# A change to a kernel

A Trainium2 kernel in Tile for eight cores. Each change is traced through the code before it is run; then its result is given, and at the end why.

## The inputs

From the reference program:

~~~python
D_MODEL = 2048
BATCH = 1
SEQ = 256
DEPTH = 1
CHUNK = 64
BLOCK_Q = 128
FOX_HEADS = 8
FOX_HEAD_DIM = 128
FOX_WIDTH = FOX_HEADS * FOX_HEAD_DIM
RET_HEADS = 8
RET_QK_DIM = 128
RET_V_DIM = 128
RET_QK_WIDTH = RET_HEADS * RET_QK_DIM
RET_V_WIDTH = RET_HEADS * RET_V_DIM
N_BRANCHES = 2
MEM_TOKENS = 256
MEM_HEADS = 4
MEM_HEAD_DIM = 128
MEM_WIDTH = MEM_HEADS * MEM_HEAD_DIM
PEER_HEADS = 8
PEER_NKEYS = 128
PEER_QUERY_DIM = 256
PEER_TOPK = 16
N_EXPERTS = PEER_NKEYS * PEER_NKEYS
PEER_TOKEN_BLOCK = 128
ROPE_BASE = 10000.0
EPS = 1e-6
IN_SPLIT_SIZES = (FOX_WIDTH, FOX_WIDTH, FOX_WIDTH, FOX_HEADS, RET_QK_WIDTH, RET_QK_WIDTH, RET_V_WIDTH, RET_V_WIDTH, N_BRANCHES * D_MODEL)
N_IN = sum(IN_SPLIT_SIZES)
kernel_name = 'hybrid_fox_retention_peer_block'
_drawn_inputs = setup_float32
def setup_float32(seed: int = 0) -> dict:
    key = jax.random.key(0)
    ks = jax.random.split(key, 24)
    f32 = jnp.float32
    L = DEPTH
    def nrm(k, shape, scale):
        return jax.random.normal(k, shape, f32) * scale
    def gain(k, n):
        return 1.0 + 0.02 * jax.random.normal(k, (L, n), f32)
    return {
        'x': nrm(ks[0], (BATCH, SEQ, D_MODEL), 1.0),
        'mem': nrm(ks[1], (BATCH, MEM_TOKENS, D_MODEL), 1.0),
        'ln_mix_g': gain(ks[2], D_MODEL),
        'w_in': nrm(ks[3], (L, D_MODEL, N_IN), D_MODEL ** -0.5),
        'b_forget': jax.random.uniform(ks[4], (L, FOX_HEADS), f32, 1.0, 6.0),
        'fox_q_norm_g': gain(ks[5], FOX_HEAD_DIM),
        'fox_k_norm_g': gain(ks[6], FOX_HEAD_DIM),
        'ret_norm_g': gain(ks[7], RET_V_WIDTH),
        'w_fox_up': nrm(ks[8], (L, FOX_WIDTH, D_MODEL), FOX_WIDTH ** -0.5),
        'w_ret_up': nrm(ks[9], (L, RET_V_WIDTH, D_MODEL), RET_V_WIDTH ** -0.5),
        'w_out': nrm(ks[10], (L, D_MODEL, D_MODEL), D_MODEL ** -0.5),
        'ln_mem_g': gain(ks[11], D_MODEL),
        'mem_norm_g': gain(ks[12], D_MODEL),
        'w_mq': nrm(ks[13], (L, D_MODEL, MEM_WIDTH), D_MODEL ** -0.5),
        'w_mkv': nrm(ks[14], (L, D_MODEL, 2 * MEM_WIDTH), D_MODEL ** -0.5),
        'mem_q_norm_g': gain(ks[15], MEM_HEAD_DIM),
        'mem_k_norm_g': gain(ks[16], MEM_HEAD_DIM),
        'w_mo': nrm(ks[17], (L, MEM_WIDTH, D_MODEL), MEM_WIDTH ** -0.5),
        'ln_ffn_g': gain(ks[18], D_MODEL),
        'w_peer_q': nrm(ks[19], (L, D_MODEL, PEER_HEADS * PEER_QUERY_DIM), D_MODEL ** -0.5),
        'peer_sub_keys': nrm(ks[20], (L, PEER_HEADS, 2, PEER_NKEYS, PEER_QUERY_DIM // 2), (PEER_QUERY_DIM // 2) ** -0.5),
        'peer_u': nrm(ks[21], (L, N_EXPERTS, D_MODEL), D_MODEL ** -0.5),
        'peer_v': nrm(ks[22], (L, N_EXPERTS, D_MODEL), 0.5),
    }
def setup_float32(seed=0):
    import zlib
    import numpy as np
    out = dict(_drawn_inputs(seed))
    spreads = {}
    factors = {'fox_q_norm_g': 3.803,
     'fox_k_norm_g': 4.058,
     'ret_norm_g': 2.78,
     'ln_mem_g': 5.513,
     'mem_norm_g': 4.335,
     'mem_q_norm_g': 5.488,
     'mem_k_norm_g': 4.537,
     'ln_ffn_g': 6.226}
    for name, (base, spread) in spreads.items():
        noise = np.random.default_rng([zlib.crc32(name.encode()), seed]).standard_normal(out[name].shape)
        drawn = base * np.exp(spread * noise) if base else spread * noise
        out[name] = jnp.asarray(drawn.astype(out[name].dtype))
    for name, factor in factors.items():
        out[name] = (out[name] * factor).astype(out[name].dtype)
    return out
def setup_inputs():
    return {k: jnp.asarray(v).astype(jnp.bfloat16) for k, v in setup_float32(0).items()}
~~~

## The kernel

This version passes the check below. Parts that the changes do not touch are left out, as marked.

~~~python
import math
import numpy as np
import concourse.bass as bass
from concourse import mybir
from concourse.masks import make_identity
BF = mybir.dt.bfloat16
F16 = mybir.dt.float16
F32 = mybir.dt.float32
U32 = mybir.dt.uint32
AF = mybir.ActivationFunctionType
OP = mybir.AluOpType
AX = mybir.AxisListType
ALL = ("core_a", "core_b", "hbm")
RG = [list(range(8))]
EPS = 1e-6
NEG = -1e30
def input_shard_spec():
    return {
        "w_fox_up": (None, None, ALL),
        "w_ret_up": (None, None, ALL),
        "w_out": (None, None, ALL),
        "w_mo": (None, None, ALL),
# ... lines 23 to 35 left out
def _tables():
# ... lines 37 to 54 left out
    for c in range(8):
        hs[c, :, c % 2] = 128.0 * EPS / 2048.0
    return cs.astype(np.float16), dec.astype(np.float16), sel, hs
def kernel(tc, ins, outs):
    nc = tc.nc
    V, S, G, T = nc.vector, nc.scalar, nc.gpsimd, nc.tensor
    pid = nc.partition_id()
    cs_np, dec_np, sel_np, hs_np = _tables()
    cs_d = nc.inline_tensor(cs_np, name="cs_tab")
# ... lines 64 to 66 left out
    ET = mybir.EngineType
# ... lines 68 to 74 left out
    ):
        def B(shape, dt=BF):
            return blk.tile(shape, dt, name="b", tag="b")
        def PS(shape, dt=F32):
            return pp.tile(shape, dt, name="p", tag="p")
        def O(shape, dt, name):
            return one.tile(shape, dt, name=name)
        def AG(shape, dt, name):
            return big.tile(shape, dt, name=name, tag="ag")
        def F2(shape, dt=F32):
            return rot.tile(shape, dt, name="f2", tag="f2", bufs=5)
        def F1(shape, dt=F32):
            return rot.tile(shape, dt, name="f1", tag="f1", bufs=10)
        def bc(ap, shape):
            return ap.to_broadcast(shape)
        class Exchange:
            def __init__(self, outs_, marks=None):
                self.marks, self.waited = marks, 0
                self.outs = [o if isinstance(o, bass.AP) else o[:] for o in outs_]
                self.cm = tc.collective(replica_groups=RG, shared_outs=self.outs, sems=len(outs_))
                self.cc = self.cm.__enter__()
                self.inc = []
            def send(self, src, **kw):
                j = len(self.inc)
                self.inc.append(self.cc.remote_dma_broadcast_einops(self.outs[j], src, remote_sem=self.cc.sems[j], **kw))
                if j + 1 in (self.marks or [len(self.outs)]):
                    while self.waited <= j:
                        w = self.waited
                        self.cc.wait_inc(self.cc.sems[w], self.inc[w], acquire=[self.outs[w]])
                        self.waited += 1
                if j + 1 == len(self.outs):
                    self.cm.__exit__(None, None, None)
        GATHER = dict(repeat="R p f -> S p R f")
        ROWS = dict(repeat="R p f -> S (R p) f")
# ... lines 109 to 111 left out
        def after_sends():
            gate_on[0] = G.memset(tick[:], 0.0)
        def load(dst, src):
            d = nc.sync.dma_start(dst, src)
            if gate_on[0] is not None:
                tc.add_manual_dep(d.ins, gate_on[0].ins.name, mybir.DependencyInfo(
                    mybir.DependencyClass.Sync, mybir.DependencyReason.DATA), reason="paced load")
                gate_on[0] = None
            return d
        HT = 128
# ... lines 122 to 136 left out
        o1 += [scr[:, x, h] for x in range(2) for h in range(2)]
        ex = Exchange(o1, marks=range(1, len(o1) + 1))
        S.preload_act_table_set("natural_log_exp_and_others")
        vt0 = O([16, 128], BF, "vt0")
        S.dma_start(vt0[:], ins["ln_mix_g"][0, :].rearrange("(k p) -> k p", p=128))
        NV = 11
# ... lines 143 to 149 left out
        bfg = O([128, 1], BF, "bfg")
        S.dma_start(bfg[:], bc(ins["b_forget"][0:1, 0:1], [128, 1]))
        xb = [B([128, 2048]) for _ in range(2)]
        for t in range(2):
            load(xb[t][:], ins["x"][0, 128 * t:128 * t + 128, :])
        w_in = ins["w_in"]
        def wrows(ap, halves=(0, 1)):
            ts_ = []
            for h in halves:
                t = B([128, 8, 256])
                load(t[:], ap(1024 * h).rearrange("(k p) n -> p k n", p=128))
                ts_.append(t)
            return ts_
        FF, GL = 3072, 7176
        off_a = pid * 896 + (pid // 4) * 8
        off_b = pid * 896 + ((pid + 5) // 8) * 8 + 384
        wA, wB = [], []
        for q in range(4):
            for ws, off, n in ((wA, off_a, 384), (wB, off_b, 512)):
                t = B([128, 4, n])
                load(t[:], w_in[0, 512 * q:512 * q + 512, bass.ds(off, n)].rearrange("(k p) n -> p k n", p=128))
                ws.append(t)
        def gate_half(br, h):
            t = B([128, 8, 256])
            load(t[:], w_in[0, 1024 * h:1024 * h + 1024, bass.ds(pid * 256 + GL + 2048 * br, 256)]
                 .rearrange("(k p) n -> p k n", p=128))
            return t
        w_g1 = [gate_half(1, 0)]
        w_ff = O([128, 16], BF, "w_ff")
        load(w_ff[:], w_in[0, :, bass.ds(pid + FF, 1)].rearrange("(k p) n -> p (k n)", p=128))
        w_g1.append(gate_half(1, 1))
        cst = F1([128, 2, 256], F16)
        load(cst[:], cs_d[:, :, :])
        dec = O([128, 384], F16, "dec")
        load(dec[:], dec_d[bass.ds(pid, 1), :, :].rearrange("o p f -> p (o f)"))
        def up_w(nm):
            t = B([128, 8, 256])
            load(t[:], ins[nm][0].rearrange("(k p) n -> p k n", p=128))
            return t
        idf = O([128, 128], F32, "idf")
        make_identity(nc, idf[:])
        idb = O([128, 128], BF, "idb")
        V.tensor_copy(idb[:], idf[:])
        idh = O([128, 128], F16, "idh")
        V.tensor_copy(idh[:], idf[:])
        ones = O([128, 128], BF, "ones")
        G.memset(ones[:], 1.0)
        epsc = O([128, 3], F32, "epsc")
        G.memset(epsc[:, 0:1], EPS)
        G.memset(epsc[:, 1:2], 128.0 * EPS * EPS)
        G.memset(epsc[:, 2:3], 0.0)
        tri = O([128, 256], BF, "tri")
        G.memset(tri[:], 1.0)
        G.affine_select(out=tri[:, 0:128], in_=tri[:, 0:128], compare_op=OP.is_ge, fill=0.0, base=0,
                        pattern=[[1, 128]], channel_multiplier=-1)
        negm = O([128, 128], BF, "negm")
        G.memset(negm[:], 0.0)
        G.affine_select(out=negm[:], in_=negm[:], compare_op=OP.is_ge, fill=NEG, base=0,
                        pattern=[[-1, 128]], channel_multiplier=1)
        swp = O([128, 128], F16, "swp")
        V.tensor_copy(swp[:, 0:64], idf[:, 64:128])
        V.tensor_copy(swp[:, 64:128], idf[:, 0:64])
        c8 = O([8, 128], F32, "c8")
        G.memset(c8[:], 1.0 / 2048.0)
        c8e = O([8, 1], F32, "c8e")
        G.memset(c8e[:], 128.0 * EPS / 2048.0)
        hsel = O([128, 128], F16, "hsel")
        G.memset(hsel[:], 0.0)
        for l in range(2):
            G.affine_select(out=hsel[:].rearrange("p (h a) -> p h a", a=16), in_=hsel[:].rearrange("p (h a) -> p h a", a=16),
                            compare_op=OP.not_equal, fill=1.0, base=-8 * l, pattern=[[-1, 8], [0, 16]], channel_multiplier=1)
        part = B([128, 8, 256], F16)
        G.memset(part[:], 0.0)
        iota = O([128, 128], F16, "iota")
        G.iota(iota[:], [[1, 128]], base=0, channel_multiplier=0, allow_small_or_imprecise_dtypes=True)
        p0 = PS([128, 16], BF)
        T.transpose(p0[:], vt0[:], idb[0:16, 0:16])
        g_mix = O([128, 16], F32, "g_mix")
        V.tensor_copy(g_mix[:], p0[:])
        def xp_unit(src, gain, res, t, h, kb=8):
            pt = PS([128, 8, 128], BF)
            for k in range(8):
                m = T.transpose(pt[:, k, :], src[t][:, 1024 * h + 128 * k:1024 * h + 128 * k + 128], idb[:])
            V.tensor_tensor(res[h][:, :, 128 * t:128 * t + 128], pt[:],
                            bc(gain[:, 8 * h:8 * h + 8].unsqueeze(2), [128, 8, 128]), OP.mult)
            return m
        def sumsq(src, nm):
            ssq = O([128, 2], F32, nm + "_ssq")
            for t in range(2):
                junk = B([128, 2048])
                S.activation(junk[:], src[t][:], AF.Square, accum_out=ssq[:, t:t + 1])
            return ssq
        def rowstats(ssq, nm):
            R = O([128, 2], F32, nm + "_R")
            V.tensor_scalar(R[:], ssq[:], 1.0 / 2048.0, EPS, OP.mult, OP.add)
            ln = O([128, 2], F32, nm + "_ln")
            S.activation(ln[:], R[:], AF.Ln)
            rs = O([128, 2], F32, nm + "_rs")
            S.activation(rs[:], ln[:], AF.Exp, scale=-0.5)
            pR = PS([128, 256])
            for t in range(2):
                T.matmul(pR[:, 128 * t:128 * t + 128], bc(R[:, t:t + 1], [128, 128]), idf[:], start=True, stop=True)
            eR = F1([128, 256])
            V.tensor_scalar(eR[:], pR[:], 128.0 * EPS, None, OP.mult)
            return rs, eR, pR
        def kx(a, k):
            return a[k // 8][:, k % 8, :]
        def projT(ps, w, act):
            for k in range(16):
                r = T.matmul(ps, w(k), kx(act, k), start=k == 0, stop=k == 15)
            return r
        def projN(ps, w, act, t):
            for k in range(16):
                T.matmul(ps, kx(act, k)[:, 128 * t:128 * t + 128], w(k), start=k == 0, stop=k == 15)
        def col(w):
            return lambda k: w[:, k, :]
        def rsqrt(dst, src, scale=1.0, bias=None):
            l = rot.tile(list(dst.shape), F32, name="rsl", tag="rsl%d" % math.prod(dst.shape[1:]),
                         bufs=1 if math.prod(dst.shape[1:]) > 256 else 2)
            S.activation(l[:], src, AF.Ln, scale=scale, bias=epsc[:, 2:3] if bias is None else bias)
            S.activation(dst, l[:], AF.Exp, scale=-0.5)
        xg = [B([128, 8, 256], F16) for _ in range(2)]
        for t in range(2):
            for h in range(2):
                xp_unit(xb, g_mix, xg, t, h)
        ssq = sumsq(xb, "x")
        p_w = [PS([128, 2, 256]) for _ in range(4)]
        def proj_quad(q):
            for j in range(7):
                for k in range(4):
                    w = wA[q][:, k, 128 * j:128 * j + 128] if j < 3 else wB[q][:, k, 128 * j - 384:128 * j - 256]
                    T.matmul(p_w[j // 2][:, j % 2, :], w, kx(xg, 4 * q + k), start=q + k + j % 2 == 0,
                             stop=q + k == 6 and (j % 2 == 1 or j == 6))
        proj_quad(0)
        proj_quad(1)
        pv = PS([128, NV], BF)
        T.transpose(pv[:], vt[:], idb[0:NV, 0:NV])
        rstd, eR, pR = rowstats(ssq, "x")
        lnb = F1([128, 256])
        S.activation(lnb[:], pR[:], AF.Ln)
        rstd_b = O([128, 256], F32, "rstd_b")
        S.activation(rstd_b[:], lnb[:], AF.Exp, scale=-0.5)
        vT = O([128, NV], F32, "vT")
        V.tensor_copy(vT[:], pv[:])
        V.tensor_scalar(vT[:, 1:2], vT[:, 1:2], math.sqrt(128.0), None, OP.mult)
        g_fq, g_fk, g_ret, g_mq, g_mk = (vT[:, j:j + 1] for j in range(5))
        g_memn, g_lm, g_ffn = vT[:, 5:7], vT[:, 7:9], vT[:, 9:11]
        proj_quad(2)
        proj_quad(3)
        for j in range(7):
            (S.copy if j // 2 % 2 else V.tensor_copy)(part[:, bass.ds((pid * 7 + j) % 8, 1), :], p_w[j // 2][:, j % 2:j % 2 + 1, :])
        ex.send(part[:], **A2A)
        after_sends()
        w_g0 = [gate_half(0, h) for h in range(2)]
        w_ru = up_w("w_ret_up")
        w_fu = up_w("w_fox_up")
        mo_ = F1([128, 2, 256], BF)
        load(mo_[:], ins["mem"][0].rearrange("(t p) n -> p t n", p=128))
        w_mk = F2([128, 2, 512], BF)
        load(w_mk[:], ins["w_mkv"][0, :, 0:512].rearrange("(k p) n -> p k n", p=128))
        w_mv = F2([128, 2, 512], BF)
        load(w_mv[:], ins["w_mkv"][0, :, 512:1024].rearrange("(k p) n -> p k n", p=128))
        def head(j):
            return rx[:, bass.ds((pid + j + 1) // 8 + j, 1), :].rearrange("p o t -> p (o t)")
        p_ff = PS([128, 2])
        for t in range(2):
            projN(p_ff[:, t:t + 1], lambda k: w_ff[:, k:k + 1], xg, t)
        zf = O([128, 2], F32, "zf")
        V.tensor_tensor(zf[:], p_ff[:], rstd[:], OP.mult)
        bff = O([128, 1], F32, "bff")
        V.tensor_copy(bff[:], bfg[:])
        V.tensor_scalar(zf[:], zf[:], bff[:, 0:1], None, OP.add)
        az = O([128, 2], F32, "az")
        S.activation(az[:], zf[:], AF.Abs)
        S.activation(az[:], az[:], AF.Exp, scale=-1.0)
        S.activation(az[:], az[:], AF.Ln, bias=1.0)
        nlf = O([128, 2], F32, "nlf")
        V.tensor_scalar(nlf[:], zf[:], -1.0, 0.0, OP.mult, OP.max)
        V.tensor_tensor(nlf[:], nlf[:], az[:], OP.add)
        nh = O([128, 2, 2], F16, "nh")
        V.tensor_copy(nh[:, 0, :], nlf[:])
        V.tensor_tensor(nh[:, 1, :], nlf[:], nh[:, 0, :], OP.subtract)
        rqk16 = O([128, 2, 256], F16, "rqk16")
        def rot_in(j):
            q16 = F1([128, 256], F16)
            V.tensor_tensor(q16[:], head(3 + j), rstd_b[:], OP.mult)
            return q16
        def rot_out(j, q16):
            p_rr = PS([128, 256])
            T.matmul(p_rr[:], swp[:], q16[:], start=True, stop=True)
            t1 = F1([128, 256])
            G.tensor_tensor(t1[:], q16[:], cst[:, 0, :], OP.mult)
            t2 = F1([128, 256])
            V.tensor_tensor(t2[:], p_rr[:], cst[:, 1, :], OP.mult)
            V.tensor_tensor(rqk16[:, j, :], t1[:], t2[:], OP.add)
        def softmax(p_s, out16, nm):
            mx = O([128, 1], F32, nm + "_mx")
            V.reduce_max(mx[:], p_s, axis=AX.X)
            V.tensor_scalar(mx[:], mx[:], -1.0, None, OP.mult)
            z = O([128, 1], F32, nm + "_z")
            S.activation(out16, p_s, AF.Exp, bias=mx[:, 0:1], accum_out=z[:])
            V.reciprocal(z[:], z[:])
            V.tensor_scalar(out16, out16, z[:, 0:1], None, OP.mult)
        P16 = O([128, 384], F16, "P16")
        def fox_logits(t):
            n = 128 * (t + 1)
            p_s = PS([128, n])
            T.matmul(p_s[:], qkn[:, 0, 128 * t:128 * t + 128], qkn[:, 1, 0:n], start=True, stop=False)
            for hl in range(2):
                for u in range(t + 1):
                    T.matmul(p_s[:, 128 * u:n], bc(nh[:, hl, u:u + 1], [128, 128]), tri[:, 0:n - 128 * u],
                             start=False, stop=False)
            T.matmul(p_s[:, 128 * t:n], idb[:], negm[:], start=False, stop=True)
            return p_s
        gt = [F2([128, 2, 256]) for _ in range(2)]
        p_g = {}
        def gate_mm(br, w, nt, h):
            if h == 0:
                p_g[br, nt] = PS([128, 256])
            for k in range(8):
                m = T.matmul(p_g[br, nt][:], w[h][:, k, 128 * nt:128 * nt + 128], xg[h][:, k, :],
                             start=h + k == 0, stop=h + k == 8)
            if h == 1:
                V.tensor_tensor(gt[br][:, nt, :], p_g[br, nt][:], rstd_b[:], OP.mult)
            return m
        for nt in range(2):
            gate_mm(1, w_g1, nt, 0)
        sqk = F1([128, 2, 256], BF)
        for j in range(2):
            S.activation(sqk[:, j, :], head(j), AF.Square)
        q16 = [rot_in(j) for j in range(2)]
        gate_mm(1, w_g1, 0, 1)
        p_ss = PS([128, 2, 256])
        T.matmul(p_ss[:], ones[:], sqk[:], start=True, stop=True)
        ssk = F2([128, 2, 256])
        V.tensor_tensor(ssk[:], p_ss[:], bc(eR[:].unsqueeze(1), [128, 2, 256]), OP.add)
        rqk = F2([128, 2, 256])
        rsqrt(rqk[:], ssk[:])
        zg = F1([128, 256])
        G.tensor_tensor(zg[:], head(6), rstd_b[:], OP.mult)
        for j in range(2):
            rot_out(j, q16[j])
        p_rv = PS([128, 2, 128], F16)
        p_fv = PS([128, 2, 128], F16)
        for t in range(2):
            T.transpose(p_rv[:, t, :], head(5)[:, 128 * t:128 * t + 128], idh[:])
        for t in range(2):
            T.transpose(p_fv[:, t, :], head(2)[:, 128 * t:128 * t + 128], idh[:])
        rvm = O([128, 2], F32, "rvm")
        rv16 = O([128, 2, 128], F16, "rv16")
        V.reduce_sum(rvm[:], p_rv[:], axis=AX.X)
        V.tensor_scalar(rvm[:], rvm[:], 1.0 / 128.0, None, OP.mult)
        for t in range(2):
            V.tensor_scalar(rv16[:, t, :], p_rv[:, t, :], rvm[:, t:t + 1], rstd[:, t:t + 1], OP.subtract, OP.mult)
        gate_mm(1, w_g1, 1, 1)
        qkn = O([128, 2, 256], F16, "qkn")
        V.scalar_tensor_tensor(qkn[:, 0, :], head(0), g_fq, rqk[:, 0, :], OP.mult, OP.mult)
        V.scalar_tensor_tensor(qkn[:, 1, :], head(1), g_fk, rqk[:, 1, :], OP.mult, OP.mult)
        p_a = PS([128, 384])
        T.matmul(p_a[:, 0:256], rqk16[:, 1, 0:128], rqk16[:, 0, :], start=True, stop=True)
        T.matmul(p_a[:, 256:384], rqk16[:, 1, 128:256], rqk16[:, 0, 128:256], start=True, stop=True)
        att = O([128, 384], F16, "att")
        V.tensor_tensor(att[:], p_a[:], dec[:], OP.mult)
        gate_mm(0, w_g0, 0, 0)
        p_s0, p_s1 = fox_logits(0), fox_logits(1)
        p_y = PS([128, 256])
        T.matmul(p_y[:], rv16[:, 0, :], att[:, 0:256], start=True, stop=False)
        T.matmul(p_y[:, 128:256], rv16[:, 1, :], att[:, 256:384], start=False, stop=True)
        fv16 = O([128, 2, 128], F16, "fv16")
        for t in range(2):
            S.activation(fv16[:, t, :], p_fv[:, t, :], AF.Copy, scale=rstd[:, t:t + 1])
        ysq = F1([128, 256], BF)
        S.activation(ysq[:], p_y[:], AF.Square)
        gate_mm(0, w_g0, 1, 0)
        p_v = PS([128, 256])
        T.matmul(p_v[:], ones[:], ysq[:], start=True, stop=True)
        softmax(p_s0[:], P16[:, 0:128], "fox0")
        yr = F1([128, 256])
        rsqrt(yr[:], p_v[:], scale=1.0 / 128.0, bias=epsc[:, 0:1])
        zc = F1([128, 256])
        G.tensor_scalar(zc[:], zg[:], -80.0, None, OP.max)
        S.activation(zc[:], zc[:], AF.Exp, scale=-1.0)
        S.activation(zc[:], zc[:], AF.Ln, bias=1.0)
        S.activation(zc[:], zc[:], AF.Exp, scale=-1.0)
        softmax(p_s1[:], P16[:, 128:384], "fox1")
        sg = F1([128, 256])
        V.scalar_tensor_tensor(sg[:], zg[:], g_ret, zc[:], OP.mult, OP.mult)
        o_ret = O([128, 256], F16, "o_ret")
        V.tensor_tensor(yr[:], yr[:], sg[:], OP.mult)
        V.tensor_tensor(o_ret[:], p_y[:], yr[:], OP.mult)
        ex.send(o_ret[:], **GATHER)
        gate_mm(0, w_g0, 0, 1)
        p_pt = PS([128, 384], F16)
        for u in range(3):
            T.transpose(p_pt[:, 128 * u:128 * u + 128], P16[:, 128 * u:128 * u + 128], idh[:])
        PT = O([128, 384], F16, "PT")
        V.tensor_copy(PT[:], p_pt[:])
        p_o = PS([128, 256])
        T.matmul(p_o[:], fv16[:, 0, :], PT[:, 0:256], start=True, stop=False)
        T.matmul(p_o[:, 128:256], fv16[:, 1, :], PT[:, 256:384], start=False, stop=True)
        o_fox = O([128, 256], F16, "o_fox")
        S.copy(o_fox[:], p_o[:])
        ex.send(o_fox[:], **GATHER)
        S.activation(gt[1][:], gt[1][:], AF.Sigmoid)
        after_sends()
        xo = F1([128, 2, 256], BF)
        load(xo[:], ins["x"][0, :, bass.ds(pid * 256, 256)].rearrange("(t p) n -> p t n", p=128))
        hs = O([8, 2], F32, "hs")
        load(hs[:], hs_d[bass.ds(pid, 1), :, :].rearrange("o p f -> p (o f)"))
        def out_ap(r):
            return ins["w_out"][0, r:r + 1024, :]
        w_out = wrows(out_ap)
        w_mq = B([128, 2, 512])
        load(w_mq[:], ins["w_mq"][0].rearrange("(k p) n -> p k n", p=128))
        w_mo = B([128, 4, 256])
        load(w_mo[:], ins["w_mo"][0].rearrange("(r p) n -> p r n", p=128))
        gate_mm(0, w_g0, 1, 1)
        for nt in range(2):
            S.activation(gt[0][:, nt, :], gt[0][:, nt, :], AF.Sigmoid)
        S.preload_act_table_set("natural_log_exp_and_others")
        def colsums(sq, n):
            p_q = PS([128, n])
            for nt in range(2):
                T.matmul(p_q[:], ones[:], sq[nt], start=nt == 0, stop=nt == 1)
            row_ = F1([1, n])
            S.copy(row_[:], p_q[0:1, :])
            return row_
        p_m = PS([128, 2, 256], BF)
# ... lines 478 to 481 left out
        for nt in range(2):
            V.tensor_scalar(mgo[:, nt, :], p_m[:, nt, :], g_memn[:, nt:nt + 1], None, OP.mult)
        msq = F1([128, 2, 256], BF)
        S.activation(msq[:], p_m[:], AF.Square)
        kp = B([128, 4, 2, 256], F16)
        vp = B([128, 4, 2, 2, 128], F16)
        for h in range(4):
# ... lines 489 to 491 left out
            for d in range(2):
                (S.copy if h % 2 else V.tensor_copy)(kp[:, h, d, :], p_k[:])
            if h == 1:
                row_m = colsums([msq[:, nt, :] for nt in range(2)], 256)
        ex.send(row_m[:], **ROWS)
        ex.send(kp[:].rearrange("p h d f -> p (h d) f"), **A2A)
        for t in range(2):
            p_v = PS([128, 512])
            for nt in range(2):
                T.matmul(p_v[:], mgo[:, nt, 128 * t:128 * t + 128], w_mv[:, nt, :], start=nt == 0, stop=nt == 1)
            for d in range(2):
                (S.copy if t else V.tensor_copy)(vp[:, :, d, t, :], p_v[:].rearrange("p (h e) -> p h e", h=4))
        ex.send(vp[:].rearrange("p h d t e -> p (h d) (t e)"), **A2A)
        m_r = F2([128, 2, 256])
        for nt in range(2):
            p_u = PS([128, 256])
# ... lines 508 to 511 left out
        for x in range(2):
            ts_ = slice(HT * x, HT * x + HT)
            p_u = PS([128, 2, HT])
            for nt in range(2):
                for k in range(8):
                    T.matmul(p_u[:, nt, :], w_fu[:, k, 128 * nt:128 * nt + 128], oall[1][:, k, ts_],
                             start=nt + k == 0, stop=nt + k == 8)
            m_f = F1([128, 2, HT])
            V.tensor_tensor(m_f[:], p_u[:], gt[0][:, :, ts_], OP.mult)
            V.tensor_tensor(m16[x][:], m_f[:], m_r[:, :, ts_], OP.add)
            ex.send(m16[x][:].rearrange("p j t -> p (j t)"), **GATHER)
        def wmm(p, w, a, half, start=False, nts=(0, 1)):
            for nt in nts:
                for r in range(4 * half, 4 * half + 4):
                    for j in range(2):
                        T.matmul(p[:, nt, :], w[half][:, (2 * r + j) % 8, 128 * nt:128 * nt + 128], a(r, j),
                                 start=start and nt + j + r == 0, stop=half == 1 and nt + j == 2 and r == 7)
        def share(p, gain):
            g16 = F1([128, 2, HT], F16)
            V.tensor_tensor(g16[:], p, bc(gain.unsqueeze(2), [128, 2, HT]), OP.mult)
            sq = F1([128, 2, HT], BF)
            S.activation(sq[:], p, AF.Square)
            return g16, sq
        def q_part(x):
            qp = F1([128, 4, HT], F16)
            for g in range(2):
                p_qp = PS([128, 2, HT])
                for h in range(2):
                    for nt in range(2):
                        c0 = 256 * g + 128 * h
                        T.matmul(p_qp[:, h, :], w_mq[:, nt, c0:c0 + 128], a1[x][0][:, nt, :],
                                 start=h + nt == 0, stop=h + nt == 2)
                (S.copy if g else V.tensor_copy)(qp[:, 2 * g:2 * g + 2, :], p_qp[:])
            ex.send(qp[:].rearrange("p h (b t) -> p (h b) t", b=2), **A2A)
        def q_row(x):
            ex.send(colsums([a1[x][1][:, nt, :] for nt in range(2)], HT)[:], **ROWS)
        def ma(x):
            return lambda r, j: mall[x][:, r, j, :]
        def pq_ap(r):
            return ins["w_peer_q"][0, r:r + 1024, :]
        x1o = F2([128, 2, 2, HT])
        p_x = [PS([128, 2, HT]) for _ in range(2)]
        for x in range(2):
            for nt in range(2):
                T.matmul(p_x[x][:, nt, :], xo[:, x, 128 * nt:128 * nt + 128], idb[:], start=nt == 0, stop=False)
        us, UT = {}, {}
        NPE = 3
        def u_load(il):
            us[il] = B([128, 2048])
            load(us[il][:], ins["peer_u"][0, 128 * il:128 * il + 128, :])
        u_units = [(il, hf) for il in range(NPE) for hf in range(2)]
        u_ps = []
        def fill_mm():
            il, hf = u_units.pop(0)
            if hf == 0:
                UT[il] = B([128, 16, 128])
            p_ut = PS([128, 8, 128], BF)
            for k in range(8):
                T.transpose(p_ut[:, k, :], us[il][:, 1024 * hf + 128 * k:1024 * hf + 128 * k + 128], idb[:])
            u_ps.append((UT[il][:, 8 * hf:8 * hf + 8, :], p_ut))
        def fill_ev(eng):
            d_, p_ = u_ps.pop(0)
            eng(d_, p_[:])
        def fill(n, act=False):
            for _ in range(n):
                fill_mm()
                fill_ev(S.copy if act else V.tensor_copy)
        p_s, p_sq, rq, mx, PM, z, sqs = {}, {}, {}, {}, {}, {}, {}
        def q_in(x):
            p_q = PS([128, 64])
            for r in range(8):
                T.matmul(p_q[:], idh[:], qr[x][:, r, :], start=r == 0, stop=r == 7)
            mq16 = O([128, 64], F16, "mq16_%d" % x)
            V.tensor_copy(mq16[:], p_q[:])
            sq = F1([128, 64], BF)
            S.activation(sq[:], p_q[:], AF.Square)
            p_sq = PS([64, 1])
            for b in range(2):
                T.matmul(p_sq[:], s8a[x][:, 64 * b:64 * b + 64], hs[:, b:b + 1], start=b == 0, stop=False)
            return mq16, sq, p_sq
        wmm(p_x[0], w_out, ma(0), 0)
# ... lines 593 to 607 left out
        rstd_m = O([128, 2], F32, "rstd_m")
        rsqrt(rstd_m[:], p_rm[:], bias=epsc[:, 0:1])
        p_mk = PS([128, 256])
        for r in range(8):
            T.matmul(p_mk[:], idh[:], kr[:, r, :], start=r == 0, stop=r == 7)
        sk = F1([128, 256], BF)
        S.activation(sk[:], p_mk[:], AF.Square)
        p_sk = PS([128, 256])
        T.matmul(p_sk[:], bc(c8e[:], [8, 128]), s8m[:], start=True, stop=False)
        wmm(p_x[1], w_out, ma(1), 1, nts=(0,))
        T.matmul(p_sk[:], ones[:], sk[:], start=False, stop=True)
        wmm(p_x[1], w_out, ma(1), 1, nts=(1,))
        gmm = O([128, 1], F32, "gmm")
        V.tensor_scalar(gmm[:], g_mk, g_mq, math.sqrt(128.0), OP.mult, OP.mult)
        rk = F1([128, 256])
        rsqrt(rk[:], p_sk[:], bias=epsc[:, 1:2])
        a1.append(share(p_x[1][:], g_lm))
        qa = q_in(0)
# ... lines 626 to 631 left out
        VT = []
        def v_load(n):
            for _ in range(n):
                vtile = B([128, 2048])
                il = len(VT)
                load(vtile[:], ins["peer_v"][0, 128 * il:128 * il + 128, :])
                VT.append(vtile)
        def logits(x, mq16, sq, p_sq):
            p_s[x] = PS([64, 256])
            T.matmul(p_s[x][:], mq16[:], mk16[:], start=True, stop=True)
            T.matmul(p_sq[:], sq[:], ones[:, 0:1], start=False, stop=True)
            rq[x] = O([64, 1], F32, "rq%d" % x)
            rsqrt(rq[x][:], p_sq[:], bias=epsc[0:64, 1:2])
        def exps_of(x):
            PM[x] = O([64, 256], F16, "PM%d" % x)
            z[x] = O([64, 1], F32, "mem_z%d" % x)
            S.activation(PM[x][:], p_s[x][:], AF.Exp, bias=mx[x][:, 0:1], scale=rq[x][:, 0:1], accum_out=z[x][:])
        def probs(x):
            V.reciprocal(z[x][:], z[x][:])
            V.tensor_scalar(PM[x][:], PM[x][:], z[x][:, 0:1], None, OP.mult)
            p_pm = PS([128, 2, 64], F16)
            for m in range(2):
                T.transpose(p_pm[:, m, :], PM[x][:, 128 * m:128 * m + 128], idh[0:64, 0:64])
            return p_pm
        def probs_t(x, p_pm):
            PMT = O([128, 2, 64], F16, "PMT%d" % x)
            V.tensor_copy(PMT[:], p_pm[:])
            return PMT
        def attend(x, PMT):
            p_om = PS([128, 64])
            for m in range(2):
                T.matmul(p_om[:], mv16[:, m, :], PMT[:, m, :], start=m == 0, stop=m == 1)
            om16 = O([128, 64], F16, "om16_%d" % x)
            V.tensor_copy(om16[:], p_om[:])
            ex.send(om16[:], **GATHER)
        def row_max(x):
            mx[x] = O([64, 1], F32, "mem_mx%d" % x)
            V.reduce_max(mx[x][:], p_s[x][:], axis=AX.X)
        def row_scale(x):
            V.scalar_tensor_tensor(mx[x][:], mx[x][:], -1.0, rq[x][:], OP.mult, OP.mult)
# ... lines 672 to 675 left out
        for t in range(2):
            for r in range(8):
                T.matmul(p_mv[t][:], idh[:], vr[:, r, 128 * t:128 * t + 128], start=r == 0, stop=r == 7)
        exps_of(0)
        p_pm = probs(0)
        mv16 = O([128, 2, 128], F16, "mv16")
        V.tensor_scalar(mv16[:, 0, :], p_mv[0][:], rstd_m[:, 0:1], None, OP.mult)
        S.activation(mv16[:, 1, :], p_mv[1][:], AF.Copy, scale=rstd_m[:, 1:2])
        PMT = probs_t(0, p_pm)
        qb = q_in(1)
# ... lines 686 to 693 left out
        fill_mm()
        x1g = F2([128, 2, 2, HT])
        for x in range(2):
            S.copy(x1o[:, x], p_x[x][:])
            G.tensor_tensor(x1g[:, x], x1o[:, x], bc(g_ffn.unsqueeze(2), [128, 2, HT]), OP.mult)
        fill_ev(S.copy)
        fill_ev(S.copy)
        p_pm = probs(1)
        PMT = probs_t(1, p_pm)
        x2o = O([128, 2, 2, HT], F32, "x2o")
        sq2 = [F1([128, 2, HT], BF) for _ in range(2)]
        def mem_out(x):
            p_x2 = PS([128, 2, HT])
            for nt in range(2):
                for h in range(4):
                    T.matmul(p_x2[:, nt, :], w_mo[:, h, 128 * nt:128 * nt + 128],
                             omall[x][:, 2 * h:2 * h + 2, :].rearrange("p b t -> p (b t)"),
                             start=nt + h == 0, stop=nt + h == 4)
            return p_x2
        def x2_share(x, p_x2):
            g16 = F1([128, 2, HT], F16)
            for nt in range(2):
                V.scalar_tensor_tensor(g16[:, nt, :], p_x2[:, nt, :], g_ffn[:, nt:nt + 1], x1g[:, x, nt, :],
                                       OP.mult, OP.add)
            ex.send(g16[:].rearrange("p j t -> p (j t)"), **GATHER)
            V.tensor_tensor(x2o[:, x], p_x2[:], x1o[:, x], OP.add)
            S.activation(sq2[x][:], x2o[:, x], AF.Square)
        p_xa = mem_out(0)
# ... lines 722 to 726 left out
        keysT = O([128, 2, 128], BF, "keysT")
        S.copy(keysT[:], p_kt[:])
        fill_mm()
        fill_mm()
        fill_ev(V.tensor_copy)
        fill_ev(S.copy)
        x2_share(1, mem_out(1))
        fill_mm()
        fill_mm()
        fill_ev(V.tensor_copy)
        for x in range(2):
            ex.send(colsums([sq2[x][:, nt, :] for nt in range(2)], HT)[:], **ROWS)
        after_sends()
        v_load(2)
        fill_ev(S.copy)
        st = {}
        for x in range(2):
# ... lines 744 to 746 left out
        def peer_scores(x, between=None):
            p_pq = PS([128, 2, HT])
            wmm(p_pq, w_pq, lambda r, j: x2all[:, x, r, j, :], 0, True)
            p_r2 = PS([128, HT])
            T.matmul(p_r2[:], c8[:], s8b[x][:], start=True, stop=True)
            rsqrt(r2b[:, x], p_r2[:], bias=epsc[:, 0:1])
            if between:
                between()
            wmm(p_pq, w_pq, lambda r, j: x2all[:, x, r, j, :], 1)
            pq16 = O([128, 2, HT], F16, "pq16_%d" % x)
            V.tensor_tensor(pq16[:], p_pq[:], bc(r2b[:, x].unsqueeze(1), [128, 2, HT]), OP.mult)
            return pq16
        def score_out(x, pq16):
            scs = F1([128, 2, HT])
            for hf in range(2):
                p_sc = PS([128, HT])
                T.matmul(p_sc[:], keysT[:, hf, :], pq16[:, hf, :], start=True, stop=True)
                (S.copy if hf else V.tensor_copy)(scs[:, hf, :], p_sc[:])
            for hf in range(2):
                ex.send(scs[:, hf, :].rearrange("p (s t) -> p s t", s=8), **A2A)
        gel = O([128, 16, 256], F16, "gel")
        p_e, u_next, e_next = {}, [0], [0]
        def u_mm(rs=range(8)):
            il = u_next[0]
            if rs[0] == 0:
                p_e[il] = PS([128, 2, HT])
            u_next[0] += rs[-1] == 7
            for r in rs:
                for j in range(2):
                    T.matmul(p_e[il][:], UT[il][:, 2 * r + j, :], x2all[:, :, r, j, :], start=j + r == 0, stop=j + r == 8)
        def u_ev():
            il = e_next[0]
            e_next[0] += 1
            e_, r_ = p_e[il][:].rearrange("p x t -> p (x t)"), r2b[:].rearrange("p x t -> p (x t)")
            if il < 13:
                S.copy(gel[:, il, :], e_)
                G.tensor_tensor(gel[:, il, :], gel[:, il, :], r_, OP.mult)
            else:
                V.tensor_tensor(gel[:, il, :], e_, r_, OP.mult)
# ... lines 786 to 790 left out
        def u_xbar(n):
            for _ in range(n):
                il = NPE + x_next[0]
                x_next[0] += 1
                UT[il] = B([128, 16, 128])
                nc.sync.dma_start_transpose(UT[il][:], ins["peer_u"][0, 128 * il:128 * il + 128, :])
# ... lines 797 to 802 left out
        s2d = nc.dram_tensor("s2d", [2, 8, 16, 2, 128], F16)
        q3, ix16 = {}, {}
        def topk_t(x):
            p_t = PS([128, 2, 128])
            for h in (1, 0):
                T.transpose(p_t[:, h, :], scr[:, x, h].rearrange("p r t -> p (r t)"), idf[:])
            return p_t
        def topk_in(x, p_t):
            s2 = rot.tile([128, 2, 128], F16, name="s2", tag="s2")
# ... lines 812 to 824 left out
        def topk_mid(x, tops):
# ... lines 826 to 837 left out
            wc = rot.tile([128, 112], F32, name="wc", tag="wc")
# ... lines 839 to 850 left out
        def topk_end(x, eng, p_t, tops, wks, fin, t1c, dl, nm2, zz):
# ... lines 852 to 863 left out
            L = rot.tile([128, 3, 8, 16], F32, name="L", tag="L")
# ... lines 865 to 867 left out
        def topk_tr(L):
            p_x3 = PS([128, 3, 16])
            for q in range(3):
                u_mm(range(q, q + 1))
                T.matmul(p_x3[:, q, :], L[:, q].rearrange("p h a -> p (h a)"), sel[:, 8:24], start=q == 0, stop=q == 2)
            return p_x3
        def topk_out(x, p_x3):
            q3[x] = O([128, 3, 16], F32, "q3_%d" % x)
            V.tensor_copy(q3[x][:], p_x3[:])
            ix16[x] = O([128, 16], F16, "ix16_%d" % x)
            V.tensor_copy(ix16[x][:], q3[x][:, 2, :])
# ... lines 879 to 881 left out
        def g_tr(q):
            p_b[q] = PS([128, 4, 128])
            T.matmul(p_b[q][:].rearrange("p u k -> p (u k)"), hsel[:],
                     st[q // 4][:, 4 * (q % 4):4 * (q % 4) + 4, :].rearrange("p u k -> p (u k)"), start=True, stop=True)
        def g_eq(q):
            x, t = q // 4, 4 * (q % 4)
            Ab[q] = rot.tile([128, 4, 128], F16, name="Ab", tag="Ab")
            V.tensor_tensor(Ab[q][:], bc(iota[:].unsqueeze(1), [128, 4, 128]),
                            bc(ix16[x][:, t:t + 4].unsqueeze(2), [128, 4, 128]), OP.is_equal)
        def g_exp(q):
            x, t = q // 4, 4 * (q % 4)
            Eb[q] = rot.tile([128, 4, 128], F16, name="Eb", tag="Eb")
            for u in range(4):
                S.activation(Eb[q][:, u, :], p_b[q][:, u, :], AF.Exp, bias=q3[x][:, 1, t + u:t + u + 1])
        def g_mask(q):
            x, t = q // 4, 4 * (q % 4)
            Bb[q] = rot.tile([128, 4, 128], F16, name="Bb", tag="Bb")
            for u in range(4):
                V.scalar_tensor_tensor(Bb[q][:, u, :], p_b[q][:, u, :], q3[x][:, 0, t + u:t + u + 1], Eb[q][:, u, :],
                                       OP.is_ge, OP.mult)
        def g_out(q):
            p_gm = PS([128, 4, 128])
            for u in range(4):
                T.matmul(p_gm[:, u, :], Bb[q][:, u, :], Ab[q][:, u, :], start=True, stop=True)
            o = gs[q // 4][:, :, :, 4 * (q % 4):4 * (q % 4) + 4].rearrange("p c i t -> p t c i")
            i_ = p_gm[:].rearrange("p t (c i) -> p t c i", c=8)
            S.copy(o, i_)
# ... lines 909 to 982 left out
        W = gel
        def gelu(a, b):
            S.activation(gel[:, a:b, :], gel[:, a:b, :], AF.Gelu_apprx_tanh)
        def w_mul(h, a, b):
            for il in range(a, b):
                wv = gel[:, il, HT * h:HT * h + HT].rearrange("p (r t) -> p r t", t=16)
                V.tensor_tensor(wv, gr[h][:, :, il, :], wv, OP.mult)
# ... lines 990 to 998 left out
        def v_rows(p, nt, r, t0, n, start, stop):
            c0 = 256 * r + 128 * nt
            for il in range(16):
                T.matmul(p, VT[il][:, c0:c0 + 128], W[:, il, t0:t0 + n], start=start and il == 0, stop=stop and il == 15)
        def v_send(part, n):
            rp = B([128, 8, 2, n], F16)
            Exchange([rp[:].rearrange("p r j t -> p r (j t)")]).send(part[:].rearrange("p r j t -> p r (j t)"), **A2A)
            red = F1([128, 2, n])
            V.reduce_sum(red[:], rp[:].rearrange("p r j t -> p j t r"), axis=AX.X)
            return red
        def v_out(red, t0, n, fo=None):
# ... lines 1010 to 1014 left out
            ft = rot.tile([n, 256], BF, name="ft", tag="ft%d" % n)
# ... lines 1016 to 1022 left out
        part = B([128, 8, 2, 128], F16)
        p_w = [PS([128, 4, 128]) for _ in range(4)]
# ... lines 1025 to 1031 left out
        part = B([128, 8, 2, 64], F16)
# ... lines 1033 to 1046 left out
        part = B([128, 2, 8, 64], F16)
        ft = O([64, 2, 128], BF, "ft_last")
        def last_sum(nt):
            p_f = PS([64, 128])
            T.matmul(p_f[:], x2o[:, 1, nt, 64:128], idf[:], start=True, stop=False)
            for r in range(8):
                T.matmul(p_f[:], rp[:, nt, r, :], idh[:], start=False, stop=r == 7)
            V.tensor_copy(ft[:, nt, :], p_f[:])
            el.send(ft[:, nt, :], **GATHER)
        for nt in range(2):
# ... lines 1057 to 1069 left out
~~~

## The check

Each version is built for the chip and then run in the instruction-level simulator with its race detector on. The run must end, and the outputs must be finite and agree with the reference within bounds. A version can fail by a data race, a semaphore race, a deadlock, NaN or inf, wrong values, a read of memory that it has not written, or a refusal by the build. The simulator fills memory that was never written with NaN and refuses most reads of bytes that still belong to an earlier tile. Tile gives a tile its slot at its first write; tiles of one tag take their slots in the order in which the code first writes them, while other ready work may be reordered; a deadlock over slots is found when the kernel is built.

## Change 1, to the kernel above

~~~diff
--- before.py
+++ after.py
@@ -182,6 +182,7 @@
         load(cst[:], cs_d[:, :, :])
         dec = O([128, 384], F16, "dec")
         load(dec[:], dec_d[bass.ds(pid, 1), :, :].rearrange("o p f -> p (o f)"))
+        w_g0 = [gate_half(0, h) for h in range(2)]
         def up_w(nm):
             t = B([128, 8, 256])
             load(t[:], ins[nm][0].rearrange("(k p) n -> p k n", p=128))
@@ -192,6 +193,8 @@
         V.tensor_copy(idb[:], idf[:])
         idh = O([128, 128], F16, "idh")
         V.tensor_copy(idh[:], idf[:])
+        cen = O([128, 128], F16, "cen")
+        V.tensor_scalar(cen[:], idf[:], -1.0 / 128.0, None, OP.add)
         ones = O([128, 128], BF, "ones")
         G.memset(ones[:], 1.0)
         epsc = O([128, 3], F32, "epsc")
@@ -250,8 +253,11 @@
             for t in range(2):
                 T.matmul(pR[:, 128 * t:128 * t + 128], bc(R[:, t:t + 1], [128, 128]), idf[:], start=True, stop=True)
             eR = F1([128, 256])
-            V.tensor_scalar(eR[:], pR[:], 128.0 * EPS, None, OP.mult)
-            return rs, eR, pR
+            V.tensor_scalar(eR[:], pR[:], EPS, None, OP.mult)
+            e2 = F1([128, 2, 256], BF)
+            V.tensor_copy(e2[:, 0, :], eR[:])
+            V.tensor_tensor(e2[:, 1, :], eR[:], e2[:, 0, :], OP.subtract)
+            return rs, e2, pR
         def kx(a, k):
             return a[k // 8][:, k % 8, :]
         def projT(ps, w, act):
@@ -269,8 +275,8 @@
             S.activation(l[:], src, AF.Ln, scale=scale, bias=epsc[:, 2:3] if bias is None else bias)
             S.activation(dst, l[:], AF.Exp, scale=-0.5)
         xg = [B([128, 8, 256], F16) for _ in range(2)]
-        for t in range(2):
-            for h in range(2):
+        for h in range(2):
+            for t in range(2):
                 xp_unit(xb, g_mix, xg, t, h)
         ssq = sumsq(xb, "x")
         p_w = [PS([128, 2, 256]) for _ in range(4)]
@@ -284,7 +290,7 @@
         proj_quad(1)
         pv = PS([128, NV], BF)
         T.transpose(pv[:], vt[:], idb[0:NV, 0:NV])
-        rstd, eR, pR = rowstats(ssq, "x")
+        rstd, e2, pR = rowstats(ssq, "x")
         lnb = F1([128, 256])
         S.activation(lnb[:], pR[:], AF.Ln)
         rstd_b = O([128, 256], F32, "rstd_b")
@@ -297,10 +303,9 @@
         proj_quad(2)
         proj_quad(3)
         for j in range(7):
-            (S.copy if j // 2 % 2 else V.tensor_copy)(part[:, bass.ds((pid * 7 + j) % 8, 1), :], p_w[j // 2][:, j % 2:j % 2 + 1, :])
+            V.tensor_copy(part[:, bass.ds((pid * 7 + j) % 8, 1), :], p_w[j // 2][:, j % 2:j % 2 + 1, :])
         ex.send(part[:], **A2A)
         after_sends()
-        w_g0 = [gate_half(0, h) for h in range(2)]
         w_ru = up_w("w_ret_up")
         w_fu = up_w("w_fox_up")
         mo_ = F1([128, 2, 256], BF)
@@ -330,18 +335,6 @@
         V.tensor_copy(nh[:, 0, :], nlf[:])
         V.tensor_tensor(nh[:, 1, :], nlf[:], nh[:, 0, :], OP.subtract)
         rqk16 = O([128, 2, 256], F16, "rqk16")
-        def rot_in(j):
-            q16 = F1([128, 256], F16)
-            V.tensor_tensor(q16[:], head(3 + j), rstd_b[:], OP.mult)
-            return q16
-        def rot_out(j, q16):
-            p_rr = PS([128, 256])
-            T.matmul(p_rr[:], swp[:], q16[:], start=True, stop=True)
-            t1 = F1([128, 256])
-            G.tensor_tensor(t1[:], q16[:], cst[:, 0, :], OP.mult)
-            t2 = F1([128, 256])
-            V.tensor_tensor(t2[:], p_rr[:], cst[:, 1, :], OP.mult)
-            V.tensor_tensor(rqk16[:, j, :], t1[:], t2[:], OP.add)
         def softmax(p_s, out16, nm):
             mx = O([128, 1], F32, nm + "_mx")
             V.reduce_max(mx[:], p_s, axis=AX.X)
@@ -372,73 +365,70 @@
             if h == 1:
                 V.tensor_tensor(gt[br][:, nt, :], p_g[br, nt][:], rstd_b[:], OP.mult)
             return m
-        for nt in range(2):
-            gate_mm(1, w_g1, nt, 0)
+        G.tensor_tensor(cst[:], cst[:], bc(rstd_b[:].unsqueeze(1), [128, 2, 256]), OP.mult)
+        p_ss = PS([128, 2, 256])
+        for hl in range(2):
+            T.matmul(p_ss[:], ones[:], bc(e2[:, hl, :].unsqueeze(1), [128, 2, 256]), start=hl == 0, stop=False)
+        gate_mm(1, w_g1, 0, 0)
+        gate_mm(1, w_g1, 0, 1)
+        gate_mm(1, w_g1, 1, 0)
         sqk = F1([128, 2, 256], BF)
+        p_rr = PS([128, 2, 256])
+        p_vv = PS([128, 4, 128])
+        t1 = F2([128, 2, 256])
         for j in range(2):
             S.activation(sqk[:, j, :], head(j), AF.Square)
-        q16 = [rot_in(j) for j in range(2)]
-        gate_mm(1, w_g1, 0, 1)
-        p_ss = PS([128, 2, 256])
-        T.matmul(p_ss[:], ones[:], sqk[:], start=True, stop=True)
-        ssk = F2([128, 2, 256])
-        V.tensor_tensor(ssk[:], p_ss[:], bc(eR[:].unsqueeze(1), [128, 2, 256]), OP.add)
+            T.matmul(p_rr[:, j, :], swp[:], head(3 + j), start=True, stop=True)
+            G.tensor_tensor(t1[:, j, :], head(3 + j), cst[:, 0, :], OP.mult)
+        for j in range(2):
+            T.matmul(p_ss[:, j, :], ones[:], sqk[:, j, :], start=False, stop=j == 1)
+        for t in range(2):
+            T.matmul(p_vv[:, t, :], head(5)[:, 128 * t:128 * t + 128], cen[:], start=True, stop=True)
+        for t in range(2):
+            T.matmul(p_vv[:, 2 + t, :], head(2)[:, 128 * t:128 * t + 128], idh[:], start=True, stop=True)
         rqk = F2([128, 2, 256])
-        rsqrt(rqk[:], ssk[:])
+        rsqrt(rqk[:], p_ss[:])
         zg = F1([128, 256])
         G.tensor_tensor(zg[:], head(6), rstd_b[:], OP.mult)
-        for j in range(2):
-            rot_out(j, q16[j])
-        p_rv = PS([128, 2, 128], F16)
-        p_fv = PS([128, 2, 128], F16)
-        for t in range(2):
-            T.transpose(p_rv[:, t, :], head(5)[:, 128 * t:128 * t + 128], idh[:])
-        for t in range(2):
-            T.transpose(p_fv[:, t, :], head(2)[:, 128 * t:128 * t + 128], idh[:])
-        rvm = O([128, 2], F32, "rvm")
+        t2 = F2([128, 2, 256])
+        V.tensor_tensor(t2[:], p_rr[:], bc(cst[:, 1, :].unsqueeze(1), [128, 2, 256]), OP.mult)
+        V.tensor_tensor(rqk16[:], t1[:], t2[:], OP.add)
+        gate_mm(1, w_g1, 1, 1)
+        p_a = PS([128, 384])
+        T.matmul(p_a[:, 0:256], rqk16[:, 1, 0:128], rqk16[:, 0, :], start=True, stop=True)
+        T.matmul(p_a[:, 256:384], rqk16[:, 1, 128:256], rqk16[:, 0, 128:256], start=True, stop=True)
         rv16 = O([128, 2, 128], F16, "rv16")
-        V.reduce_sum(rvm[:], p_rv[:], axis=AX.X)
-        V.tensor_scalar(rvm[:], rvm[:], 1.0 / 128.0, None, OP.mult)
-        for t in range(2):
-            V.tensor_scalar(rv16[:, t, :], p_rv[:, t, :], rvm[:, t:t + 1], rstd[:, t:t + 1], OP.subtract, OP.mult)
-        gate_mm(1, w_g1, 1, 1)
+        fv16 = O([128, 2, 128], F16, "fv16")
+        for d_, o in ((rv16, 0), (fv16, 2)):
+            for t in range(2):
+                S.activation(d_[:, t, :], p_vv[:, o + t, :], AF.Copy, scale=rstd[:, t:t + 1])
         qkn = O([128, 2, 256], F16, "qkn")
         V.scalar_tensor_tensor(qkn[:, 0, :], head(0), g_fq, rqk[:, 0, :], OP.mult, OP.mult)
         V.scalar_tensor_tensor(qkn[:, 1, :], head(1), g_fk, rqk[:, 1, :], OP.mult, OP.mult)
-        p_a = PS([128, 384])
-        T.matmul(p_a[:, 0:256], rqk16[:, 1, 0:128], rqk16[:, 0, :], start=True, stop=True)
-        T.matmul(p_a[:, 256:384], rqk16[:, 1, 128:256], rqk16[:, 0, 128:256], start=True, stop=True)
         att = O([128, 384], F16, "att")
         V.tensor_tensor(att[:], p_a[:], dec[:], OP.mult)
+        zc = F1([128, 256])
+        G.tensor_scalar(zc[:], zg[:], -80.0, None, OP.max)
+        S.activation(zc[:], zc[:], AF.Exp, scale=-1.0)
+        S.activation(zc[:], zc[:], AF.Ln, bias=1.0)
+        S.activation(zc[:], zc[:], AF.Exp, scale=-1.0)
         gate_mm(0, w_g0, 0, 0)
         p_s0, p_s1 = fox_logits(0), fox_logits(1)
         p_y = PS([128, 256])
         T.matmul(p_y[:], rv16[:, 0, :], att[:, 0:256], start=True, stop=False)
         T.matmul(p_y[:, 128:256], rv16[:, 1, :], att[:, 256:384], start=False, stop=True)
-        fv16 = O([128, 2, 128], F16, "fv16")
-        for t in range(2):
-            S.activation(fv16[:, t, :], p_fv[:, t, :], AF.Copy, scale=rstd[:, t:t + 1])
         ysq = F1([128, 256], BF)
         S.activation(ysq[:], p_y[:], AF.Square)
-        gate_mm(0, w_g0, 1, 0)
+        softmax(p_s0[:], P16[:, 0:128], "fox0")
+        softmax(p_s1[:], P16[:, 128:384], "fox1")
+        gate_mm(0, w_g0, 0, 1)
         p_v = PS([128, 256])
         T.matmul(p_v[:], ones[:], ysq[:], start=True, stop=True)
-        softmax(p_s0[:], P16[:, 0:128], "fox0")
         yr = F1([128, 256])
         rsqrt(yr[:], p_v[:], scale=1.0 / 128.0, bias=epsc[:, 0:1])
-        zc = F1([128, 256])
-        G.tensor_scalar(zc[:], zg[:], -80.0, None, OP.max)
-        S.activation(zc[:], zc[:], AF.Exp, scale=-1.0)
-        S.activation(zc[:], zc[:], AF.Ln, bias=1.0)
-        S.activation(zc[:], zc[:], AF.Exp, scale=-1.0)
-        softmax(p_s1[:], P16[:, 128:384], "fox1")
         sg = F1([128, 256])
         V.scalar_tensor_tensor(sg[:], zg[:], g_ret, zc[:], OP.mult, OP.mult)
-        o_ret = O([128, 256], F16, "o_ret")
-        V.tensor_tensor(yr[:], yr[:], sg[:], OP.mult)
-        V.tensor_tensor(o_ret[:], p_y[:], yr[:], OP.mult)
-        ex.send(o_ret[:], **GATHER)
-        gate_mm(0, w_g0, 0, 1)
+        gate_mm(0, w_g0, 1, 0)
         p_pt = PS([128, 384], F16)
         for u in range(3):
             T.transpose(p_pt[:, 128 * u:128 * u + 128], P16[:, 128 * u:128 * u + 128], idh[:])
@@ -447,6 +437,10 @@
         p_o = PS([128, 256])
         T.matmul(p_o[:], fv16[:, 0, :], PT[:, 0:256], start=True, stop=False)
         T.matmul(p_o[:, 128:256], fv16[:, 1, :], PT[:, 256:384], start=False, stop=True)
+        o_ret = O([128, 256], F16, "o_ret")
+        V.tensor_tensor(yr[:], yr[:], sg[:], OP.mult)
+        V.tensor_tensor(o_ret[:], p_y[:], yr[:], OP.mult)
+        ex.send(o_ret[:], **GATHER)
         o_fox = O([128, 256], F16, "o_fox")
         S.copy(o_fox[:], p_o[:])
         ex.send(o_fox[:], **GATHER)
~~~

### Trace

1. Hunks in order.
- `w_g0` loads move up ahead of `part` (tag "b").
- `cen`, F16 [128,128], is added (256 B per partition).
- `rowstats` scales by `EPS` and returns `e2`, a BF pair in tag "f1".
- `xp_unit` runs with `h` outermost.
- The call unpacks `e2`; the seven `part` copies all go to VectorE.
- `rot_in` and `rot_out` go.
- The attention section is rewritten: `cst` scaled in place; `p_ss`, `p_rr`, `p_vv` one bank each; `t1`, `t2` in tag "f2"; `ssk`, `rvm`, `p_rv`, `p_fv` gone; `zc`, `softmax`, `gate_mm` and the `o_ret` send moved.

2. Tag "b". The printed first writes were `xb` 2, `wA`/`wB` 8, `w_g1` 2, `part`, `xg` 2, `junk` 2, then `w_g0` 2. Now `w_g0` takes places 13 and 14, and `junk` ends at 19. The pool's count is left out. Could `junk` starve? If slots ran short at `junk`, `proj_quad(0)` needs only `xg`, `wA[0]`, `wB[0]` and PSUM, all written earlier, and its end frees two weight slots without waiting on `junk`. `part` and `xg` are the tighter ones. The end of the kernel keeps sixteen `VT` tiles readable in `v_rows`, plus a `part` and an `rp`, so the pool plausibly holds at least 18 slots against the 17 printed first writes up to `xg`. No cycle shows.

3. The gate: `after_sends()` sets `gate_on[0]`, and the next `load` consumes it. That was `w_g0[0]` and is now `w_ru`. The dependency is still attached to exactly one load, and `w_g0` is an input read with no hazard against the exchange.

4. `e2`. `pR[m,n]` is R of token n. `eR = EPS*R`; `e2[:,0]` is its BF rounding and `e2[:,1]` the remainder. `ones` sums 128 equal rows, giving 128·EPS·R, the amount formerly added by `ssk`. Both VectorE instructions read SBUF and write SBUF. `lnb` still reads `pR`.

5. `p_ss` accumulation. [128,2,256] F32 is 2048 B, one bank, 512 columns. At `hl=0` start is true over all 512 columns, so the bits clear, then set. `hl=1` adds. Then `sqk[:,0]` adds to columns 0–255 and `sqk[:,1]` to 256–511, both with `start=False`. Do the intervening `gate_mm` groups clear these bits? They start in `p_g` tiles, which are other PSUM tiles; the Trainium skill's PSUM page limits the clearing to the bank and quadrants that the matmul writes. Only the last has stop, and that page says `last_mm` has no observable effect. `rsqrt` then reads sum of squares plus epsilon, correct.

6. `p_rr` and `p_vv`. In `p_rr`, `j=0` and `j=1` each start over 256 disjoint columns; the second start clears bits, not data, and nothing accumulates afterwards. `p_vv` is 4×128 F32, 2048 B, four complete single matmuls, same argument. ScalarE reads `p_vv` while later columns might be written: both accesses belong to one tile, whose cross-engine accesses in a bank Tile orders.

7. Values. `cen[k,n]` is 1−1/128 on the diagonal and −1/128 off it, both exact in F16. `head(5)` slice transposed times `cen` gives v minus its mean over the head dimension; scaling by `rstd` gives the former `rv16`. `head(2)` against `idh` gives the plain transpose, scaled into `fv16` as before. The rotary: `swp` permutes rows, and `rstd_b` varies by column, so multiplying both halves of `cst` by it commutes with the swap. `rqk16 = head*cos*rstd + swap(head)*sin*rstd`, the same quantity. All F16 matmul pairs match: `head` was already transposed through F16 `idh`.

8. `cst` readiness. It is written by its load, then rewritten by GpSimd with `rstd_b`, which ScalarE wrote earlier. Readers `t1` (GpSimd) and `t2` (VectorE) come later in code. GpSimd after GpSimd needs a dependency, which Tile's access tracking supplies; each partition is also served by the same core. GpSimd touches no PSUM: `t1` reads `head` and `cst`. `t2` has only one PSUM input.

9. Tag "f2", five slots. First writes: `w_mk`, `w_mv`, `gt[1]` (at `gate_mm(1, w_g1, 0, 1)`), `t1`, `rqk`: all five taken. `t2` is sixth. `w_mk` and `w_mv` stay until the memory projections, `gt[1]` until `m_r`, and `t1` is freed only by `V.tensor_tensor(rqk16[:], t1[:], t2[:], OP.add)`, which needs `t2`. So is there a cycle? `rqk` remains: its readers are the two `qkn` instructions, later in the code on the same engine as `t2`. They need `head(0)`, `head(1)`, `vT` and `rqk`, none depending on `t2` or on `rqk16`; `qkn` itself is a single-slot tile. Ready work may be reordered, so they can go ahead, free `rqk`, and give `t2` its slot. `gt[0]` follows once `t1` or `t2` is freed. The price is a delay of the rotary path.

10. Could PSUM stop `qkn`? `rqk` needs `p_ss`, the first tile of this section, with matmuls on `e2` and `sqk` only. `p_rr`, `p_vv`, `p_g` precede them; together five tiles. `p_a` waits for `rqk16`, hence for `t2`, but nothing that `qkn` needs comes after `p_a`. Then `p_g[0,0]`, `p_s0`, `p_s1` make eight if only `p_g[1,0]` is free. By then `qkn` exists, so `p_ss` is free, and `att` frees `p_a` for `p_y`. If `pp` has eight banks' worth, this closes.

11. Tag "f1", ten slots: `cst`, `eR`, `e2`, `lnb`, `mo_`, `sqk`, `zg`, `zc`, `ysq`, `yr` is ten; `sg` is eleventh and takes `eR`'s slot, finished when `e2[:,1]` was written. `e2`'s two BF halves fill 1024 B, the same as an F32 [128,256].

12. Gates: (1,0) runs h 0,1; (1,1) 0 then 1; (0,0) 0,1; (0,1) 0, then 1 in the unchanged line. Eight calls, each bank started once. `w_g0` is loaded before its use.

13. Sends: `o_ret` still precedes `o_fox`, so `self.outs[j]` indices hold, each with its own semaphore and wait. `p_y` and `yr` live slightly longer.

14. Names: no printed line still reads `eR`, `ssk`, `rvm`, `q16` or `rot_in` after their removal. Space grows by `cen`'s 256 B less `rvm`'s small tile; the total cannot be formed.

15. Weighing: the arithmetic agrees and no unordered access turned up. The riskiest new access is the first write of `t2` in a full tag "f2"; the `qkn` lines, which read `rqk` without needing `t2`, close it provided the scheduler passes them forward. The forecast is a pass, with a slot deadlock at build as the main residual.

Verdict before the run: it passes the check (chance of passing: 77 in 100).

### Result

The version deadlocked.

~~~text
concourse.bass_interp.DeadlockException: Deadlock detected!
Tile f2_547 (needed by I-548, InstTensorTensor from kernel.py::394) is waiting for a slot of tag 'f2' (without tag= or offset=, a tile's tag is its name) of pool 'rot' (bufs=5); all of that tag's slots are held by f2_438, f2_440, f2_493, f2_528, f2_541.
If the tiles on a line above must be live at the same time, raise bufs= for their tag or give some of them another tag.
Core 0, ins I-549, InstTensorTensor from kernel.py::395 deadlocked waiting for instruction I-548, InstTensorTensor from kernel.py::394 to complete in instruction I-549
Core 0, ins I-558, InstTensorTensor from kernel.py::366 deadlocked waiting for instruction I-549, InstTensorTensor from kernel.py::395 to start in instruction I-558
Core 0, ins I-560, InstMatmult from kernel.py::398 deadlocked waiting for instruction I-549, InstTensorTensor from kernel.py::395 to complete in instruction I-560
Core 0, ins I-561, InstMatmult from kernel.py::399 deadlocked waiting for instruction I-549, InstTensorTensor from kernel.py::395 to complete in instruction I-561
Core 0, ins I-561, InstMatmult from kernel.py::399 deadlocked waiting for instruction I-560, InstMatmult from kernel.py::398 to start in instruction I-561
Core 0, ins I-569, InstTensorScalarPtr from kernel.py::406 deadlocked waiting for instruction I-558, InstTensorTensor from kernel.py::366 to start in instruction I-569
Core 0, ins I-570, InstTensorScalarPtr from kernel.py::407 deadlocked waiting for instruction I-569, InstTensorScalarPtr from kernel.py::406 to start in instruction I-570
Core 0, ins I-572, InstTensorTensor from kernel.py::409 deadlocked waiting for instruction I-560, InstMatmult from kernel.py::398 to complete in instruction I-572
Core 0, ins I-572, InstTensorTensor from kernel.py::409 deadlocked waiting for instruction I-561, InstMatmult from kernel.py::399 to complete in instruction I-572
Core 0, ins I-572, InstTensorTensor from kernel.py::409 deadlocked wait
~~~

## Trying a fix

I-548, line 394, is the first write of `t2`, named f2_547. By order of first writes, the five holders are `w_mk` (f2_438), `w_mv` (f2_440), `gt[1]` (f2_493), `t1` (f2_528) and `rqk` (f2_541). I-549, line 395, needs `t2` and would free `t1`. I-558, line 366 in `gate_mm`, must start after I-549, and the `qkn` writes I-569 and I-570 (406, 407) start after it. They are the only readers of `rqk`, so VectorE's order closes the cycle; step 9 wrongly let them pass forward. The whole-width `t2` in tag "f2" set it off. The waits at 398, 399 and 409 follow; the text is cut there. A repair must finish `rqk` before `t2` is written. Moving the `qkn` writes does so without more buffers.

~~~diff
--- before.py
+++ after.py
@@ -391,4 +391,7 @@
         zg = F1([128, 256])
         G.tensor_tensor(zg[:], head(6), rstd_b[:], OP.mult)
+        qkn = O([128, 2, 256], F16, "qkn")
+        V.scalar_tensor_tensor(qkn[:, 0, :], head(0), g_fq, rqk[:, 0, :], OP.mult, OP.mult)
+        V.scalar_tensor_tensor(qkn[:, 1, :], head(1), g_fk, rqk[:, 1, :], OP.mult, OP.mult)
         t2 = F2([128, 2, 256])
         V.tensor_tensor(t2[:], p_rr[:], bc(cst[:, 1, :].unsqueeze(1), [128, 2, 256]), OP.mult)
@@ -403,7 +406,4 @@
             for t in range(2):
                 S.activation(d_[:, t, :], p_vv[:, o + t, :], AF.Copy, scale=rstd[:, t:t + 1])
-        qkn = O([128, 2, 256], F16, "qkn")
-        V.scalar_tensor_tensor(qkn[:, 0, :], head(0), g_fq, rqk[:, 0, :], OP.mult, OP.mult)
-        V.scalar_tensor_tensor(qkn[:, 1, :], head(1), g_fk, rqk[:, 1, :], OP.mult, OP.mult)
         att = O([128, 384], F16, "att")
         V.tensor_tensor(att[:], p_a[:], dec[:], OP.mult)
~~~

Both `qkn` writes need only the received heads, `vT` and `rqk`, all produced without `t2`. They release `rqk`, so `t2` takes the fifth "f2" slot; the `rqk16` sum then frees `t1` and `t2` before `gt[0]` needs one. No tile or byte is added, and the values stay the same. What remains is a fault hidden behind the deadlock: a slot of "b" or of PSUM, or accuracy of the scaled F16 `cst`. The counts for these look sound. Chance of passing: 86 in 100.

The patched version passed the check.

The run confirms that finishing `rqk` before `t2` removes the slot deadlock; it was not run on a chip. The patch cures the fault and keeps the whole change. The sine product and the `rqk16` sum now stand behind `rsqrt` and both `qkn` writes, which `t2` needs while it waits for the slot of `rqk`. "The counts for these look sound" was a guess for "b" and PSUM, whose slot numbers are left out. "A repair must finish `rqk` before `t2` is written" was too strong: as the message says, more `bufs` or another tag would also give `t2` a slot, if the memory allows it.

## Why change 1 failed

The deciding rule is that VectorE starts these instructions in the written order; it comes from the message's waits "to start". A slot's last reader must therefore not stand behind the first write that waits for the slot. Before the change `t1` and `t2` were "f1" tiles. Tag "f2" then had `ssk` and `rqk` as its fourth and fifth, and the sixth, `gt[0]`, could take the slot of `ssk` once `rsqrt` had read it.

On a chip. The build stops while the instructions are being ordered, so no program exists and nothing reaches a chip.

The trace in hindsight. Step 9 went wrong. It counted the six tiles correctly, found that all five slots were held, and saw that `rqk` was the one left to free. It then closed with "Ready work may be reordered, so they can go ahead". That did not hold here: the message's waits "to start" hold VectorE to the written order, so the `qkn` instructions could not go ahead of `t2`.

The order in the code shows the danger: the write of `t2`, the `rqk16` sum and the `gt` write inside `gate_mm(1, w_g1, 1, 1)` all stand before the `qkn` writes, and all run on `V`. The Trainium skill's PSUM page calls the VectorE queue strict FIFO, so the engine itself overtakes nothing. Only the order set at the build could have put `qkn` first, and the message shows that it did not. The patched version writes that order into the code, and it passed.

Step 15 repeated the assumption with "provided the scheduler passes them forward" and made it the basis of a pass. Step 10's analysis of PSUM rested on it too. Step 14 is wrong in a small point without effect on the result: the new lines inside `rowstats` still read `eR`, which is defined there.

To carry over. When a change moves temporaries into a rotating tag, list the tag's first writes in code order and, for each one beyond `bufs`, require a holder whose last reader can run without it, with a separate holder for each such write. Where the engine starts its instructions in the written order, as VectorE does here, that reader either stands before it in the code, or runs on another engine and waits, by data, slot or queue order, for nothing that needs the new tile. On such an engine a reader later in the code does not close the case, even though other ready work may be reordered.
